# # Query staging on the Pool engine as one full-width masked multiply, plus added same-engine waits in norms, attention and conv-FFN, and separate scratch columns in the sparse-attention input

A Trainium2 kernel in raw Bass, reviewed for correctness before it was run.

## The reference

~~~python
import math
import jax
import jax.numpy as jnp
from jax import lax
import numpy as np
D_MODEL = 1024
BATCH = 1
SEQ = 512
DEPTH = 4
N_MIXERS = 3
N_HEADS = 16
HEAD_DIM = 64
Q_DIM = N_HEADS * HEAD_DIM
N_KV_HEADS = 4
GQA_GROUP = N_HEADS // N_KV_HEADS
WINDOW = 128
BLOCK = 128
GMLP_WIDTH = D_MODEL
GMLP_CHUNK = 128
GMLP_GROUPS = 8
GMLP_GROUP_DIM = GMLP_WIDTH // GMLP_GROUPS
KV_RANK = 128
IDX_HEADS = 8
IDX_DIM = 64
TOPK_MAX = 256
REL_BUCKETS = 32
REL_MAX_DIST = 128
D_FF = 2816
CONV_WIDTH = 3
EPS = 1e-6
SWA_IN = (N_HEADS + 2 * N_KV_HEADS) * HEAD_DIM
DSA_SPLITS = (Q_DIM, Q_DIM + KV_RANK, Q_DIM + KV_RANK + IDX_HEADS * IDX_DIM, Q_DIM + KV_RANK + IDX_HEADS * IDX_DIM + IDX_DIM)
DSA_IN = DSA_SPLITS[3] + IDX_HEADS
kernel_name = 'hybrid_swa_gmlp_dsa_convffn'
def rms_norm(x, g):
    xf = x.astype(jnp.float32)
    y = xf * lax.rsqrt(jnp.mean(xf * xf, axis=-1, keepdims=True) + EPS)
    return (y * g.astype(jnp.float32)).astype(x.dtype)
def layer_norm(x, g, b):
    xf = x.astype(jnp.float32)
    mu = jnp.mean(xf, axis=-1, keepdims=True)
    var = jnp.mean(jnp.square(xf - mu), axis=-1, keepdims=True)
    y = (xf - mu) * lax.rsqrt(var + EPS) * g.astype(jnp.float32) + b.astype(jnp.float32)
    return y.astype(x.dtype)
def rel_bucket(dist):
    max_exact = REL_BUCKETS // 2
    d = jnp.maximum(dist, 0)
    df = jnp.maximum(d, 1).astype(jnp.float32)
    large = max_exact + (jnp.log(df / max_exact) / math.log(REL_MAX_DIST / max_exact) * (REL_BUCKETS - max_exact)).astype(jnp.int32)
    large = jnp.minimum(large, REL_BUCKETS - 1)
    return jnp.where(d < max_exact, d, large)
def to_blocks(t):
    b, s = t.shape[:2]
    return jnp.moveaxis(t.reshape((b, s // BLOCK, BLOCK) + t.shape[2:]), 1, 0)
def from_blocks(t):
    nb, b = t.shape[:2]
    return jnp.moveaxis(t, 0, 1).reshape((b, nb * BLOCK) + t.shape[3:])
def swa_sink_attention(x, w_in, sinks, w_out, rel_bias):
    b, s, _ = x.shape
    nb = s // BLOCK
    q, k, v = jnp.split(x @ w_in, [Q_DIM, Q_DIM + N_KV_HEADS * HEAD_DIM], axis=-1)
    q = q.reshape(b, s, N_KV_HEADS, GQA_GROUP, HEAD_DIM)
    def with_prev(t):
        t = t.reshape(b, nb, BLOCK, N_KV_HEADS, HEAD_DIM)
        prev = jnp.pad(t, ((0, 0), (1, 0), (0, 0), (0, 0), (0, 0)))[:, :-1]
        return jnp.moveaxis(jnp.concatenate([prev, t], axis=2), 1, 0)
    kw, vw = with_prev(k), with_prev(v)
    q_pos = jnp.arange(BLOCK)[:, None] + BLOCK
    k_pos = jnp.arange(2 * BLOCK)[None, :]
    dist = q_pos - k_pos
    band = (dist >= 0) & (dist < WINDOW)
    first = (jnp.arange(nb) == 0)[:, None, None]
    mask = band[None] & ~(first & (k_pos < BLOCK)[None])
    bias = rel_bias[rel_bucket(dist)].astype(jnp.float32)
    bias = bias.reshape(BLOCK, 2 * BLOCK, N_KV_HEADS, GQA_GROUP).transpose(2, 3, 0, 1)
    sink = sinks.astype(jnp.float32).reshape(N_KV_HEADS, GQA_GROUP)[..., None, None]
    scale = HEAD_DIM ** -0.5
    def block_attn(args):
        qb, kb, vb, mb = args
        sc = jnp.einsum('bqkgd,bskd->bkgqs', qb, kb).astype(jnp.float32) * scale + bias
        sc = jnp.where(mb, sc, -jnp.inf)
        m = jnp.maximum(jnp.max(sc, axis=-1, keepdims=True), sink)
        p = jnp.exp(sc - m)
        p = p / (jnp.sum(p, axis=-1, keepdims=True) + jnp.exp(sink - m))
        return jnp.einsum('bkgqs,bskd->bqkgd', p.astype(vb.dtype), vb)
    o = lax.map(block_attn, (to_blocks(q), kw, vw, mask))
    return from_blocks(o).reshape(b, s, Q_DIM) @ w_out
def chunked_gmlp(x, w_in, ln_g, ln_b, w_s, b_s, w_out):
    b, s, _ = x.shape
    nc = s // GMLP_CHUNK
    u, v = jnp.split(jax.nn.gelu(x @ w_in), 2, axis=-1)
    v = layer_norm(v, ln_g, ln_b).reshape(b, nc, GMLP_CHUNK, GMLP_GROUPS, GMLP_GROUP_DIM)
    causal = jnp.tril(jnp.ones((GMLP_CHUNK, GMLP_CHUNK), dtype=bool))
    ws = jnp.where(causal, w_s, jnp.zeros_like(w_s))
    mixed = jnp.einsum('gts,bnsgc->bntgc', ws, v) + b_s.T[:, :, None]
    return (u * mixed.reshape(b, s, GMLP_WIDTH)) @ w_out
def dsa_attention(x, w_in, kv_norm_g, kidx_norm_g, w_uk, w_uv, w_out, rel_bias):
    b, s, _ = x.shape
    top_k = min(TOPK_MAX, s // 4)
    q, c_kv, q_idx, k_idx, w_idx = jnp.split(x @ w_in, list(DSA_SPLITS), axis=-1)
    q = q.reshape(b, s, N_HEADS, HEAD_DIM)
    c_kv = rms_norm(c_kv, kv_norm_g)
    q_abs = jnp.einsum('bshd,rhd->bshr', q, w_uk)
    q_idx = q_idx.reshape(b, s, IDX_HEADS, IDX_DIM)
    k_idx = rms_norm(k_idx, kidx_norm_g)
    w_idx = w_idx * (IDX_HEADS ** -0.5 * IDX_DIM ** -0.5)
    key_pos = jnp.arange(s)
    scale = HEAD_DIM ** -0.5
    def block(args):
        n, qa, qi, wi = args
        q_pos = n * BLOCK + jnp.arange(BLOCK)
        sc = jax.nn.relu(jnp.einsum('bqhd,bsd->bqhs', qi, k_idx))
        sc = jnp.einsum('bqh,bqhs->bqs', wi, sc).astype(jnp.float32)
        sc = jnp.where(key_pos[None, :] <= q_pos[:, None], sc, -jnp.inf)
        _, idx = lax.top_k(sc, top_k)
        c_sel = jax.vmap(lambda c, i: c[i])(c_kv, idx)
        dist = q_pos[None, :, None] - idx
        bias = jnp.moveaxis(rel_bias[rel_bucket(dist)], -1, 1).astype(jnp.float32)
        logits = jnp.einsum('bqhr,bqkr->bhqk', qa, c_sel).astype(jnp.float32) * scale + bias
        logits = jnp.where((dist >= 0)[:, None], logits, -jnp.inf)
        p = jax.nn.softmax(logits, axis=-1).astype(c_sel.dtype)
        return jnp.einsum('bhqk,bqkr->bqhr', p, c_sel)
    nb = s // BLOCK
    o_lat = from_blocks(lax.map(block, (jnp.arange(nb), to_blocks(q_abs), to_blocks(q_idx), to_blocks(w_idx))))
    o = jnp.einsum('bshr,rhd->bshd', o_lat, w_uv).reshape(b, s, Q_DIM)
    return o @ w_out
def conv_ffn(x, w_up, conv_w, conv_b, w_down):
    h = x @ w_up
    ch = h.shape[-1]
    h = lax.conv_general_dilated(h, conv_w[:, None, :], window_strides=(1,), padding=((CONV_WIDTH - 1, 0),), dimension_numbers=('NWC', 'WIO', 'NWC'), feature_group_count=ch) + conv_b
    gate, val = jnp.split(h, 2, axis=-1)
    return (jax.nn.silu(gate) * val) @ w_down
def setup_inputs(seed: int = 0) -> dict:
    key = jax.random.key(seed)
    ks = list(jax.random.split(key, 128))
    def nrm(shape, scale):
        return jax.random.normal(ks.pop(), shape, jnp.float32) * scale
    def gain(n):
        return 1.0 + nrm((n,), 0.02)
    inp = {}
    inp['x'] = nrm((BATCH, SEQ, D_MODEL), 1.0)
    inp['rel_bias'] = nrm((REL_BUCKETS, N_HEADS), 0.5)
    for i in range(DEPTH):
        p = 'l%d_' % i
        inp[p + 'norm_pre_mix'] = gain(D_MODEL)
        inp[p + 'norm_post_mix'] = gain(D_MODEL)
        kind = i % N_MIXERS
        if kind == 0:
            inp[p + 'attn_w_in'] = nrm((D_MODEL, SWA_IN), D_MODEL ** -0.5)
            inp[p + 'attn_sinks'] = nrm((N_HEADS,), 0.5)
            inp[p + 'attn_w_out'] = nrm((Q_DIM, D_MODEL), Q_DIM ** -0.5)
        elif kind == 1:
            inp[p + 'gmlp_w_in'] = nrm((D_MODEL, 2 * GMLP_WIDTH), D_MODEL ** -0.5)
            inp[p + 'gmlp_ln_g'] = gain(GMLP_WIDTH)
            inp[p + 'gmlp_ln_b'] = nrm((GMLP_WIDTH,), 0.02)
            inp[p + 'gmlp_w_s'] = nrm((GMLP_GROUPS, GMLP_CHUNK, GMLP_CHUNK), GMLP_CHUNK ** -0.5)
            inp[p + 'gmlp_b_s'] = 1.0 + nrm((GMLP_GROUPS, GMLP_CHUNK), 0.02)
            inp[p + 'gmlp_w_out'] = nrm((GMLP_WIDTH, D_MODEL), GMLP_WIDTH ** -0.5)
        else:
            inp[p + 'dsa_w_in'] = nrm((D_MODEL, DSA_IN), D_MODEL ** -0.5)
            inp[p + 'dsa_kv_norm'] = gain(KV_RANK)
            inp[p + 'dsa_kidx_norm'] = gain(IDX_DIM)
            inp[p + 'dsa_w_uk'] = nrm((KV_RANK, N_HEADS, HEAD_DIM), KV_RANK ** -0.5)
            inp[p + 'dsa_w_uv'] = nrm((KV_RANK, N_HEADS, HEAD_DIM), KV_RANK ** -0.5)
            inp[p + 'dsa_w_out'] = nrm((Q_DIM, D_MODEL), Q_DIM ** -0.5)
        inp[p + 'norm_pre_ffn'] = gain(D_MODEL)
        inp[p + 'norm_post_ffn'] = gain(D_MODEL)
        inp[p + 'ffn_w_up'] = nrm((D_MODEL, 2 * D_FF), D_MODEL ** -0.5)
        inp[p + 'ffn_conv_w'] = nrm((CONV_WIDTH, 2 * D_FF), CONV_WIDTH ** -0.5)
        inp[p + 'ffn_conv_b'] = nrm((2 * D_FF,), 0.02)
        inp[p + 'ffn_w_down'] = nrm((D_FF, D_MODEL), D_FF ** -0.5)
    return inp
def reference(x, rel_bias,
              l0_norm_pre_mix, l0_norm_post_mix, l0_attn_w_in, l0_attn_sinks, l0_attn_w_out,
              l0_norm_pre_ffn, l0_norm_post_ffn, l0_ffn_w_up, l0_ffn_conv_w, l0_ffn_conv_b, l0_ffn_w_down,
              l1_norm_pre_mix, l1_norm_post_mix, l1_gmlp_w_in, l1_gmlp_ln_g, l1_gmlp_ln_b, l1_gmlp_w_s, l1_gmlp_b_s, l1_gmlp_w_out,
              l1_norm_pre_ffn, l1_norm_post_ffn, l1_ffn_w_up, l1_ffn_conv_w, l1_ffn_conv_b, l1_ffn_w_down,
              l2_norm_pre_mix, l2_norm_post_mix, l2_dsa_w_in, l2_dsa_kv_norm, l2_dsa_kidx_norm, l2_dsa_w_uk, l2_dsa_w_uv, l2_dsa_w_out,
              l2_norm_pre_ffn, l2_norm_post_ffn, l2_ffn_w_up, l2_ffn_conv_w, l2_ffn_conv_b, l2_ffn_w_down,
              l3_norm_pre_mix, l3_norm_post_mix, l3_attn_w_in, l3_attn_sinks, l3_attn_w_out,
              l3_norm_pre_ffn, l3_norm_post_ffn, l3_ffn_w_up, l3_ffn_conv_w, l3_ffn_conv_b, l3_ffn_w_down):
    mixers = [
        (l0_attn_w_in, l0_attn_sinks, l0_attn_w_out),
        (l1_gmlp_w_in, l1_gmlp_ln_g, l1_gmlp_ln_b, l1_gmlp_w_s, l1_gmlp_b_s, l1_gmlp_w_out),
        (l2_dsa_w_in, l2_dsa_kv_norm, l2_dsa_kidx_norm, l2_dsa_w_uk, l2_dsa_w_uv, l2_dsa_w_out),
        (l3_attn_w_in, l3_attn_sinks, l3_attn_w_out),
    ]
    norms = [
        (l0_norm_pre_mix, l0_norm_post_mix, l0_norm_pre_ffn, l0_norm_post_ffn),
        (l1_norm_pre_mix, l1_norm_post_mix, l1_norm_pre_ffn, l1_norm_post_ffn),
        (l2_norm_pre_mix, l2_norm_post_mix, l2_norm_pre_ffn, l2_norm_post_ffn),
        (l3_norm_pre_mix, l3_norm_post_mix, l3_norm_pre_ffn, l3_norm_post_ffn),
    ]
    ffns = [
        (l0_ffn_w_up, l0_ffn_conv_w, l0_ffn_conv_b, l0_ffn_w_down),
        (l1_ffn_w_up, l1_ffn_conv_w, l1_ffn_conv_b, l1_ffn_w_down),
        (l2_ffn_w_up, l2_ffn_conv_w, l2_ffn_conv_b, l2_ffn_w_down),
        (l3_ffn_w_up, l3_ffn_conv_w, l3_ffn_conv_b, l3_ffn_w_down),
    ]
    for i in range(DEPTH):
        pre_mix, post_mix, pre_ffn, post_ffn = norms[i]
        h = rms_norm(x, pre_mix)
        kind = i % N_MIXERS
        if kind == 0:
            m = swa_sink_attention(h, *mixers[i], rel_bias)
        elif kind == 1:
            m = chunked_gmlp(h, *mixers[i])
        else:
            m = dsa_attention(h, *mixers[i], rel_bias)
        x = x + rms_norm(m, post_mix)
        x = x + rms_norm(conv_ffn(rms_norm(x, pre_ffn), *ffns[i]), post_ffn)
    return x
_drawn_inputs = setup_inputs
def setup_inputs(seed=0):
    import zlib
    import numpy as np
    out = dict(_drawn_inputs(seed))
    spreads = {}
    factors = {'l0_attn_sinks': 2.736,
     'l1_gmlp_ln_g': 3.302,
     'l1_gmlp_ln_b': 3.334,
     'l1_gmlp_b_s': 2.727,
     'l1_norm_post_ffn': 2.734,
     'l2_norm_post_mix': 5.353,
     'l2_dsa_kv_norm': 5.234,
     'l2_norm_pre_ffn': 5.07,
     'l2_norm_post_ffn': 7.042,
     'l2_ffn_conv_b': 4.846,
     'l3_norm_pre_mix': 6.759,
     'l3_norm_post_mix': 31.069,
     'l3_attn_sinks': 50.724,
     'l3_norm_pre_ffn': 22.154,
     'l3_norm_post_ffn': 42.908,
     'l3_ffn_conv_b': 21.685}
    for name, (base, spread) in spreads.items():
        noise = np.random.default_rng([zlib.crc32(name.encode()), seed]).standard_normal(out[name].shape)
        drawn = base * np.exp(spread * noise) if base else spread * noise
        out[name] = jnp.asarray(drawn.astype(out[name].dtype))
    for name, factor in factors.items():
        out[name] = (out[name] * factor).astype(out[name].dtype)
    return out
~~~

## The kernel before

This version failed with a data race:

~~~text
RaceCondition: Serialization hazard (Pool instruction with Q7 core 4 reading SBUF partitions 64-79 then Pool instruction with Q7 core 0 reading SBUF partitions 64-79): the earlier instruction is Pool instruction #12 and engine Pool is only synchronized with Pool instructions through #10 when the current instruction issues; two Q7 cores both reading, or both writing, the same 16 SBUF partitions at the same time can corrupt data and hang the Pool engine (seen on trn2 hardware). Make the Pool engine wait for the earlier instruction's completion before it issues the current one.
Earlier instruction:
I-96 :  PL TensorScalarAffineSelect out=[dt.float32@bias_set:[[4096, 128], [256, 16], [1, 128]]] in=[R[Pool_val_-246811958_97], dt.float32@bias_set:[[4096, 128], [256, 16], [1, 128]]] base=0 pattern=[[0, 16], [1, 128]] channel_multiplier=-1 compare_op=AluOpType.is_gt fill_value=nan  update:S[bias_ready]++1
Current instruction:
I-103 :  PL TensorCopy wait:S[consts_made]>=5 out=[dt.float32@q_stage_set+65664:[[1024, 64], [1, 128]]] in=[dt.float32@act_set+794624:[[12288, 64], [1, 128]]]  update:S[q_staged]++1
~~~

Parts that the change does not touch are left out, as marked.

~~~python
import math
from contextlib import ExitStack
import numpy as np
import concourse.bass as bass
from concourse import mybir
P = 128
D = 1024
SEQ = 512
DEPTH = 4
KT = D // P
TT = SEQ // P
HEADS = 16
HD = 64
KV_HEADS = 4
PAIRS = HEADS // 2
FF = 2816
FFT = FF // P
GROUPS = 8
IDX_HEADS = 8
TOPK = 128
BUCKETS = 32
MAX_DIST = 128
EPS = 1e-6
RING = 4
RAW = 2
AHEAD = RING
KINDS = [i % 3 for i in range(DEPTH)]
IN_SLABS = {0: 12, 1: 16, 2: 16}
OUT_SLABS = D // P
UP_SLABS = 2 * FFT
LAYER_SLABS = [IN_SLABS[k] + OUT_SLABS + UP_SLABS + FFT for k in KINDS]
BASE = [sum(LAYER_SLABS[:i]) for i in range(DEPTH)]
SLABS = sum(LAYER_SLABS)
UNITS = PAIRS * TT
ATT = {0: 0, 2: 1, 3: 2}
MASKED = -1.0e30
FUTURE = -1.0e38
TAKEN = -3.0e38
REV = 384
# ... lines 40 to 47 left out
def build(nc, slabs, x_in, gains, conv, sinks, rel_bias, onehot, wsT, ln_g, ln_b, b_s, kv_g, kidx_g, out):
    f32, f32r, bf16 = mybir.dt.float32, mybir.dt.float32r, mybir.dt.bfloat16
    ALU = mybir.AluOpType
    ACT = mybir.ActivationFunctionType
    AX = mybir.AxisListType
    bias_dram = nc.dram_tensor("bias_dram", [P, HEADS, 2 * P], f32, kind="Internal").ap()
    bias_rows = nc.dram_tensor("bias_rows", [HEADS, REV], f32, kind="Internal").ap()
    with ExitStack() as ctx:
        def sb(name, shape, dt=f32):
            return ctx.enter_context(nc.sbuf_tensor(name, shape, dt))
        def sem(name):
            return ctx.enter_context(nc.semaphore(name))
        raw = sb("raw", [P, RAW, D])
        w_hi = sb("w_hi", [P, RING, D], f32r)
        w_lo = sb("w_lo", [P, RING, D], f32r)
        x = sb("x", [P, TT, D])
        h_hi = sb("h_hi", [P, KT, SEQ], f32r)
        h_lo = sb("h_lo", [P, KT, SEQ], f32r)
        act = sb("act", [P, 24, SEQ])
        a_hi = sb("a_hi", [P, 2, SEQ], f32r)
        a_lo = sb("a_lo", [P, 2, SEQ], f32r)
        vbuf = sb("vbuf", [P, TT, D])
        work = sb("work", [P, 4, D])
        bias = sb("bias", [P, HEADS, 2 * P])
        g_post = sb("g_post", [P, D])
        g_pre = sb("g_pre", [P, D])
        conv_sb = sb("conv_sb", [P, DEPTH, UP_SLABS, 4])
        q_stage = sb("q_stage", [P, TT, 2, P])
        mask = sb("mask", [P, TT - 1, SEQ], bf16)
        ident = sb("ident", [P, P])
        ident16 = sb("ident16", [P, P], bf16)
        sink_sb = sb("sink_sb", [P, 2, HEADS])
        nsink = sb("nsink", [P, 2, HEADS])
        kv_gain = sb("kv_gain", [P, P])
        kidx_gain = sb("kidx_gain", [P, HD])
        rb_sb = sb("rb_sb", [BUCKETS, HEADS])
        ss = sb("ss", [P, 16])
        ms = sb("ms", [P, 16])
        rt = sb("rt", [P, 16])
        rinv = sb("rinv", [P, 16])
        mx = sb("mx", [P, 2, 2])
        negm = sb("negm", [P, 2, 2])
        es_in = sb("es_in", [P, 2, 2])
        es = sb("es", [P, 2, 2])
# ... lines 92 to 95 left out
        wi = sb("wi", [P, TT, IDX_HEADS])
        top8 = sb("top8", [P, TT - 1, 8])
        bnst = sb("bnst", [P, TT, 2, 6])
        bnag = sb("bnag", [P, TT, 2])
        ps = ctx.enter_context(nc.psum_tensor("ps", [P, 8, SEQ], f32))
        raw_in = [sem(f"raw_in{r}") for r in range(RAW)]
        hi_made = sem("hi_made")
        lo_made = sem("lo_made")
        w_used = sem("w_used")
        x_loaded = sem("x_loaded")
        consts_in = sem("consts_in")
        rows_in = sem("rows_in")
        gains_in = sem("gains_in")
        layer_in = sem("layer_in")
        consts_made = sem("consts_made")
        rows_mm = sem("rows_mm")
        rows_sb = sem("rows_sb")
        rows_out = sem("rows_out")
        bias_in = sem("bias_in")
        bias_ready = sem("bias_ready")
        nsink_made = sem("nsink_made")
        m_done = sem("m_done")
        post_ss = sem("post_ss")
        post_ms = sem("post_ms")
        post_rt = sem("post_rt")
        post_r = sem("post_r")
        post_y = sem("post_y")
        x_new = sem("x_new")
        pre_ss = sem("pre_ss")
        pre_ms = sem("pre_ms")
        pre_rt = sem("pre_rt")
# ... lines 127 to 132 left out
        tap1 = sem("tap1")
        tap0 = sem("tap0")
        silu_done = sem("silu_done")
        gated = sem("gated")
# ... lines 137 to 139 left out
        q_ev = sem("q_ev")
        q_staged = sem("q_staged")
        s_done = sem("s_done")
        s_added = sem("s_added")
# ... lines 144 to 189 left out
        K_AT, Q_AT, QI_AT, SC_AT, KI_AT = 8, 16, 0, 4, 7
        WS = act[:, 8:10, :].rearrange("p a (g t) -> p (a g) t", t=P)
        LNG = act[:, 10:12, :]
        LNB = act[:, 12:14, :]
        BS = act[:, 14:16, :].rearrange("p a (g t) -> p (a g) t", t=P)
        U_AT = 16
        EXTRA = 5
        def two(ap):
            return ap.rearrange("p (a b) -> p a b", a=2)
        def toks(t):
            return slice(t * P, (t + 1) * P)
        def lagged(i, j, lag):
            j -= lag
            if j < 0:
                if isinstance(i, int) and i == 0:
                    return None
                return i - 1, j + 2 * TT
# ... lines 207 to 211 left out
        BODIES = PAIRS // 2
        block = ctx.enter_context(nc.Block())
        @block.sync
        def _(sp):
            for r in range(RAW):
                sp.dma_start(raw[:, r, :], slabs[r]).then_inc(raw_in[r], 16)
            with sp.Fori(1, SLABS // RAW) as i:
                for r in range(RAW):
                    sp.wait_ge(lo_made, RAW * i + (r - RAW + 1))
                    sp.dma_start(raw[:, r, :], slabs[RAW * i + r]).then_inc(raw_in[r], 16)
            sp.wait_ge(out_done, 16 * TT)
        @block.gpsimd
        def _(pool):
            pool.memset(ident[:, :], 0.0).then_inc(consts_made, 1)
            pool.memset(ident16[:, :], 0.0).then_inc(consts_made, 1)
            pool.memset(q_stage[:, :, :, :], 0.0).then_inc(consts_made, 1)
            pool.wait_ge(consts_made, 3)
            for m in (ident, ident16):
                pool.affine_select(out=m[:, :], in_=m[:, :], compare_op=ALU.not_equal, fill=1.0, base=0,
                                   pattern=[[-1, P]], channel_multiplier=1).then_inc(consts_made, 1)
            def mask_bias(a, kind):
                pool.wait_ge(bias_in, 16 * (a + 1))
                cur = bias[:, :, P:2 * P]
                pool.affine_select(out=cur, in_=cur, compare_op=ALU.is_ge, fill=MASKED, base=0,
                                   pattern=[[0, HEADS], [-1, P]], channel_multiplier=1).then_inc(bias_ready, 1)
                prev = bias[:, :, 0:P]
                if kind == 0:
                    pool.affine_select(out=prev, in_=prev, compare_op=ALU.is_gt, fill=MASKED, base=0,
                                       pattern=[[0, HEADS], [1, P]], channel_multiplier=-1).then_inc(bias_ready, 1)
            def stage_queries(a):
                pool.wait_ge(q_ev, PAIRS * (a + 1))
                def body(i, first):
                    for j in range(2 * TT):
                        b = j % TT
                        if not (first and j < TT):
                            pool.wait_ge(s_done, unit_no(a, i, j) - TT + 1)
                        for e in range(2):
                            pool.wait_ge(consts_made, 5)
                            c = pool.tensor_copy(q_stage[HD * e:HD * e + HD, b, e, :],
                                                 act[HD * e:HD * e + HD, 2 * i + (Q_AT + j // TT), toks(b)])
                        c.then_inc(q_staged, 1)
                body(0, True)
                with pool.Fori(1, BODIES) as i:
                    body(i, False)
            for L, kind in enumerate(KINDS):
                if kind == 1:
                    pool.wait_ge(layer_in, 64)
                    pool.affine_select(out=WS, in_=WS, compare_op=ALU.is_ge, fill=0.0, base=0,
                                       pattern=[[0, GROUPS], [1, P]], channel_multiplier=-1).then_inc(ws_masked, 1)
                else:
                    mask_bias(ATT[L], kind)
                if kind == 2:
                    for b in range(1, TT):
                        pool.wait_ge(isc_sum, IDX_HEADS * b)
                        last = act[:, SC_AT + b - 1, toks(b)]
                        pool.affine_select(out=last, in_=last, compare_op=ALU.is_ge, fill=FUTURE, base=0,
                                           pattern=[[-1, P]], channel_multiplier=1).then_inc(isc_causal, 1)
                if kind != 1:
                    stage_queries(ATT[L])
        @block.scalar
        def _(sc):
            def split_hi(c, i=0):
                if isinstance(i, int) and c + 4 * i >= SLABS:
                    return
                sc.wait_ge(raw_in[c % RAW], 32 * i + 16 * (c // RAW + 1))
                if not (isinstance(i, int) and c + 4 * i < RING):
                    sc.wait_ge(w_used, 4 * i + (c - RING + 1))
                sc.activation(w_hi[:, c % RING, :], raw[:, c % RAW, :], ACT.Copy).then_inc(hi_made, 1)
# ... lines 280 to 285 left out
            def load_bias(a):
                if a == 0:
                    sc.wait_ge(rows_sb, 1)
                    sc.dma_start(bias_rows, work[0:HEADS, 3, 0:REV]).then_inc(rows_out, 16)
                    sc.wait_ge(rows_out, 16)
                    rows = bass.AP(bias_rows.tensor, P - 1, [[REV, HEADS], [-1, P], [1, 2 * P]])
                    sc.dma_start(bias_dram.rearrange("q h s -> h q s"), rows).then_inc(rows_out, 16)
                    sc.wait_ge(rows_out, 32)
                sc.dma_start(bias[:, :, :], bias_dram).then_inc(bias_in, 16)
            def norms(k, n_last):
                post, pre = k > 0, k < 2 * DEPTH
                def sq_post(t):
                    if t < TT - 1:
                        sc.wait_ge(m_done, (TT - 1) * (k - 1) + t + 1)
                    else:
                        sc.wait_ge(w_used, n_last + 1)
                    sc.activation(two(work[:, 1, :]), ps[:, 2 * t:2 * t + 2, :], ACT.Square,
                                  accum_out=ss[:, t:t + 1]).then_inc(post_ss, 1)
                def root_post(t):
                    sc.wait_ge(post_ms, TT * (k - 1) + t + 1)
                    sc.activation(rt[:, t:t + 1], ms[:, t:t + 1], ACT.Sqrt).then_inc(post_rt, 1)
                def sq_pre(t):
                    if post:
                        sc.wait_ge(x_new, TT * (k - 1) + t + 1)
                    else:
                        sc.wait_ge(x_loaded, 16 * TT)
                    sc.activation(work[:, 1, :], x[:, t, :], ACT.Square,
                                  accum_out=ss[:, 4 + t:5 + t]).then_inc(pre_ss, 1)
                def root_pre(t):
                    sc.wait_ge(pre_ms, TT * k + t + 1)
                    sc.activation(rt[:, 4 + t:5 + t], ms[:, 4 + t:5 + t], ACT.Sqrt).then_inc(pre_rt, 1)
                def hi(t):
                    sc.wait_ge(xn_T, TT * k + t + 1)
                    sc.activation(h_hi[:, :, toks(t)], ps[:, 2 * t:2 * t + 2, :].rearrange(
                        "p a (k t) -> p (a k) t", t=P), ACT.Copy).then_inc(h_hi_made, 1)
                if post:
                    sq_post(0)
                for s in range(TT + 3):
                    if post and s + 1 < TT:
                        sq_post(s + 1)
                    if post and s < TT:
                        root_post(s)
                    if pre and 0 <= s - 3 < TT:
                        hi(s - 3)
                    if pre and 0 <= s - 2 < TT:
                        root_pre(s - 2)
                    if pre and 0 <= s - 1 < TT:
                        sq_pre(s - 1)
                    if not pre and 0 <= s - 1 < TT:
                        sc.wait_ge(x_new, TT * (k - 1) + s)
                        sc.dma_start(out[0, toks(s - 1), :], x[:, s - 1, :]).then_inc(out_done, 16)
            def down(n0, tiles, ready, r0):
                def a_part(c, i=0):
                    sc.wait_ge(ready, 4 * i + (r0 + c + 1))
                    if not (isinstance(i, int) and 4 * i + c < 2):
                        sc.wait_ge(w_used, 4 * i + (n0 + c - 1))
                    sc.wait_ge(consts_in, 16 * EXTRA)
                    sc.activation(a_hi[:, c % 2, :], act[:, 4 * i + c, :], ACT.Copy).then_inc(a_hi_made, 1)
                a_part(0)
                a_part(1)
# ... lines 346 to 358 left out
            def attention(L):
                a, kind = ATT[L], KINDS[L]
                def evac_pT(i, j):
# ... lines 362 to 364 left out
                    if not (isinstance(i, int) and i == 0 and j < 2):
                        sc.wait_ge(o_done, u - 1)
                    sc.activation(work[:, 2 + par, 0:w], ps[:, 4, 0:w], ACT.Copy).then_inc(pT_ev0, 1)
                def exps(i, j):
                    u, b, par = unit_no(a, i, j), j % TT, j % 2
# ... lines 370 to 378 left out
                def evac_oT(i, j):
                    u = unit_no(a, i, j)
                    sc.wait_ge(oT_done, u + 1)
                    sc.wait_ge(consts_in, 16 * EXTRA)
                    sc.activation(act[:, 2 * i + j // TT, :], ps[:, 7, :], ACT.Copy).then_inc(oT_ev, 1)
                def step(i, j, fresh=True):
                    if (v := lagged(i, j, 2)) and (fresh or j < 2):
# ... lines 386 to 397 left out
            def swa_in(L):
# ... lines 399 to 401 left out
                for m in range(PAIRS):
                    sc.wait_ge(w_used, n + 4 + m + 1)
                    sc.activation(act[:, Q_AT + m, :], ps[:, 4 + m % 4, :], ACT.Copy, scale=HD ** -0.5).then_inc(q_ev, 1)
                    split_hi(n + 4 + m + AHEAD)
            def gmlp_in(L):
# ... lines 407 to 412 left out
                                  ACT.Gelu_apprx_tanh).then_inc(v_ev, 1)
                    split_hi(n + 2 * p + AHEAD)
                    split_hi(n + 2 * p + 1 + AHEAD)
                for g in range(GROUPS):
                    sc.wait_ge(w_used, n + 8 + g + 1)
                    sc.activation(act[:, U_AT + g, :], ps[:, g % 4, :], ACT.Gelu_apprx_tanh).then_inc(u_ev, 1)
                    if g == 3:
                        sc.wait_ge(bn_ms, 1)
                        sc.activation(rt[:, 8:8 + TT], ms[:, 8:8 + TT], ACT.Sqrt).then_inc(bn_rt, 1)
                    split_hi(n + 8 + g + AHEAD)
            def dsa_in(L):
                n, a = BASE[L], ATT[L]
                sc.wait_ge(w_used, n + 2)
                pin = ps[:, 0:2, :].rearrange("p a (t c) -> p (a t) c", c=256)
                for t in range(TT):
                    sc.activation(work[:, 1, 0:P], pin[:, t, 0:P], ACT.Square, accum_out=ss[:, 8 + t:9 + t])
                for t in range(TT):
                    last = sc.activation(work[:, 1, 0:HD], pin[:, t, P:P + HD], ACT.Square,
                                         accum_out=ss[:, 12 + t:13 + t])
                last.then_inc(ix_ss, 1)
                sc.wait_ge(ix_ms, 1)
                sc.activation(rt[:, 8:16], ms[:, 8:16], ACT.Sqrt).then_inc(ix_rt, 1)
                split_hi(n + AHEAD)
                split_hi(n + 1 + AHEAD)
                for m in range(IDX_HEADS // 2):
                    sc.wait_ge(w_used, n + 2 + m + 1)
                    sc.activation(act[:, QI_AT + m, :], ps[:, 4 + m, :], ACT.Copy).then_inc(qi_ev, 1)
                    split_hi(n + 2 + m + AHEAD)
                sc.wait_ge(ix_T, 1)
                sc.activation(a_hi[:, 0, :], ps[:, 2, :], ACT.Copy).then_inc(c_hi_made, 1)
                for r in range((TT - 1) * IDX_HEADS):
                    w = (r // IDX_HEADS + 2) * P
                    sc.wait_ge(isc_mm, r + 1)
                    if r >= 2:
                        sc.wait_ge(isc_sum, r - 1)
                    sc.activation(work[:, 1, SEQ * (r % 2):SEQ * (r % 2) + w], ps[:, 4 + r % 4, 0:w],
                                  ACT.Relu).then_inc(isc_relu, 1)
                for o in range(16):
                    if o % 8 == 7:
                        sc.wait_ge(w_used, n + 6 + o // 8 + 1)
                    else:
                        sc.wait_ge(kvp_mm, o // 8 * 7 + o % 8 + 1)
                    dst = act[:, K_AT + o, :] if o < 8 else vbuf[:, (o - 8) // 2, (o % 2) * SEQ:(o % 2 + 1) * SEQ]
                    sc.activation(dst, ps[:, o % 4, :], ACT.Copy).then_inc(kvp_ev, 1)
                    if o % 8 == 7:
                        split_hi(n + 6 + o // 8 + AHEAD)
                for m in range(PAIRS):
                    sc.wait_ge(w_used, n + 8 + m + 1)
                    sc.activation(act[:, Q_AT + m, :], ps[:, 4 + m % 4, :], ACT.Copy, scale=HD ** -0.5).then_inc(q_ev, 1)
                    split_hi(n + 8 + m + AHEAD)
            def ffn_up(L, n0):
                def pair(c, i=0):
# ... lines 465 to 475 left out
                    split_hi(n0 + 2 * c + 1 + AHEAD, i)
                    sc.wait_ge(tap0, 4 * i + (UP_SLABS * L + 2 * c + 1))
                    sc.activation(work[:, par, 0:SEQ], work[:, par, 0:SEQ], ACT.Silu).then_inc(silu_done, 1)
                for c in range(2):
                    pair(c)
# ... lines 481 to 483 left out
            for t in range(TT):
                sc.dma_start(x[:, t, :], x_in[0, toks(t), :]).then_inc(x_loaded, 16)
            sc.dma_start(rb_sb[:, :], rel_bias).then_inc(rows_in, 16)
            sc.dma_start(work[0:BUCKETS, 2, 0:REV], onehot).then_inc(rows_in, 16)
            sc.dma_start(conv_sb[:, :, :, :], conv).then_inc(consts_in, 16)
            for s in range(2):
# ... lines 490 to 526 left out
        def _(ve):
# ... lines 528 to 533 left out
            def norms(k):
# ... lines 535 to 538 left out
                else:
                    ve.wait_ge(gains_in, 32 * k + (16 if pre else 0))
                def ms_post(t):
                    ve.wait_ge(post_ss, p0 + t + 1)
                    ve.tensor_scalar(ms[:, t:t + 1], ss[:, t:t + 1], 1.0 / D, EPS, ALU.mult, ALU.add).then_inc(post_ms, 1)
                def add(t):
                    ve.wait_ge(post_rt, p0 + t + 1)
                    ve.reciprocal(rinv[:, t:t + 1], rt[:, t:t + 1]).then_inc(post_r, 1)
                    ve.wait_ge(post_r, p0 + t + 1)
                    ve.scalar_tensor_tensor(two(work[:, 0, :]), ps[:, 2 * t:2 * t + 2, :], rinv[:, t:t + 1],
                                            two(g_post[:, :]), ALU.mult, ALU.mult).then_inc(post_y, 1)
                    ve.wait_ge(post_y, p0 + t + 1)
                    ve.tensor_tensor(x[:, t, :], x[:, t, :], work[:, 0, :], ALU.add).then_inc(x_new, 1)
                def ms_pre(t):
                    ve.wait_ge(pre_ss, q0 + t + 1)
                    ve.tensor_scalar(ms[:, 4 + t:5 + t], ss[:, 4 + t:5 + t], 1.0 / D, EPS,
                                     ALU.mult, ALU.add).then_inc(pre_ms, 1)
                def norm(t):
                    ve.wait_ge(pre_rt, q0 + t + 1)
                    ve.reciprocal(rinv[:, 4 + t:5 + t], rt[:, 4 + t:5 + t]).then_inc(pre_r, 1)
                    ve.wait_ge(pre_r, q0 + t + 1)
                    ve.scalar_tensor_tensor(work[:, 2 + t % 2, :], x[:, t, :], rinv[:, 4 + t:5 + t], g_pre[:, :],
                                            ALU.mult, ALU.mult).then_inc(xn_made, 1)
                def lo(t):
                    ve.wait_ge(h_hi_made, q0 + t + 1)
                    ve.tensor_tensor(h_lo[:, :, toks(t)], ps[:, 2 * t:2 * t + 2, :].rearrange(
                        "p a (k t) -> p (a k) t", t=P), h_hi[:, :, toks(t)].bitcast(f32), ALU.subtract).then_inc(h_made, 1)
                for s in range(TT + 3):
                    if post and s < TT:
# ... lines 568 to 596 left out
            def attention(L):
                a, kind = ATT[L], KINDS[L]
                def softmax_in(i, j):
# ... lines 600 to 606 left out
                    if not (isinstance(i, int) and i == 0 and j < 2):
                        ve.wait_ge(pT_done, u - 1)
                    ve.wait_ge(bias_ready, BIAS_READY[a])
                    last = ve.tensor_tensor(s[:, :, tail:w], ps[:, 2 * par:2 * par + 2, tail:w],
                                            bias[:, bass.ds(h, 2), 2 * P - near:2 * P], ALU.add)
                    if tail:
                        last = ve.tensor_tensor(s[:, :, 0:tail], ps[:, 2 * par:2 * par + 2, 0:tail],
                                                bias[:, bass.ds(h, 2), 0:1].to_broadcast([P, 2, tail]), ALU.add)
                    last.then_inc(s_added, 1)
                    ve.wait_ge(s_added, u + 1)
                    ve.tensor_reduce(mx[:, par, :], s[:, :, 0:w], AX.X, ALU.max).then_inc(s_max, 1)
                    ve.wait_ge(s_max, u + 1)
                    if kind == 0:
# ... lines 620 to 622 left out
                        ve.scalar_tensor_tensor(negm[:, par, :], mx[:, par, :], -1.0, nsink[:, w0, bass.ds(h, 2)],
                                                ALU.mult, ALU.min).then_inc(negm_made, 1)
                        ve.wait_ge(negm_made, v + 1)
                        ve.tensor_tensor(es_in[:, par, :], negm[:, par, :], sink_sb[:, w0, bass.ds(h, 2)],
                                         ALU.add).then_inc(sm_ready, 1)
                    else:
                        ve.tensor_scalar(negm[:, par, :], mx[:, par, :], -1.0, None, ALU.mult).then_inc(sm_ready, 1)
                def evac_pT(i, j):
                    u, b, par = unit_no(a, i, j), j % TT, j % 2
                    w = len(keys(kind, b)) * P
                    ve.wait_ge(pT_done, u + 1)
                    if not (isinstance(i, int) and i == 0 and j < 2):
                        ve.wait_ge(o_done, u - 1)
                    ve.tensor_copy(work[:, 2 + par, SEQ:SEQ + w], ps[:, 5, 0:w]).then_inc(pT_ev1, 1)
                def denominators(i, j):
                    u, par = unit_no(a, i, j), j % 2
                    ve.wait_ge(p_made, u + 1)
                    if kind == 0:
                        ve.tensor_tensor(dsum[:, par, :], den[:, par, :], es[:, par, :], ALU.add).then_inc(dsum_made, 1)
                        ve.wait_ge(dsum_made, unit_no(ATT[L] // 2, i, j) + 1)
                        ve.reciprocal(rden[:, par, :], dsum[:, par, :]).then_inc(rden_made, 1)
                    else:
                        ve.reciprocal(rden[:, par, :], den[:, par, :]).then_inc(rden_made, 1)
                def evac_o(i, j):
                    u, par = unit_no(a, i, j), j % 2
                    ve.wait_ge(o_done, u + 1)
                    ve.wait_ge(rden_made, u + 1)
                    if not (isinstance(i, int) and i == 0 and j < 2):
                        ve.wait_ge(oT_done, u - 1)
                    ve.tensor_tensor(o_sb[:, par, :].rearrange("p (e d) -> p e d", e=2),
                                     ps[:, 6, 0:P].rearrange("p (e d) -> p e d", e=2),
                                     rden[:, par, :].unsqueeze(2).to_broadcast([P, 2, HD]), ALU.mult).then_inc(o_ev, 1)
                def step(i, j, fresh=True):
                    if fresh:
                        softmax_in(i, j)
                    if (v := lagged(i, j, 2)) and (fresh or j < 2):
                        evac_pT(*v)
                    if (v := lagged(i, j, 3)) and (fresh or j < 3):
# ... lines 661 to 686 left out
            def gmlp_in(L):
# ... lines 688 to 700 left out
                ve.wait_ge(bn2, 1)
                ve.tensor_scalar(ms[:, 8:8 + TT], bnag[:, :, 1], 1.0, EPS, ALU.mult, ALU.add).then_inc(bn_ms, 1)
                for g in range(4):
                    split_lo(n + 8 + g + AHEAD)
# ... lines 705 to 707 left out
                for t in range(TT):
                    ve.tensor_scalar(vbuf[:, t, :], vbuf[:, t, :], bnag[:, t, 0:1], rinv[:, 8 + t:9 + t],
                                     ALU.subtract, ALU.mult).then_inc(ln1, 1)
                ve.wait_ge(layer_in, 64)
                for t in range(TT):
                    ve.wait_ge(ln1, t + 1)
                    ve.tensor_tensor(two(vbuf[:, t, :]), two(vbuf[:, t, :]), LNG, ALU.mult).then_inc(ln2, 1)
                for t in range(TT):
                    ve.wait_ge(ln2, t + 1)
# ... lines 717 to 719 left out
                for g in range(GROUPS):
                    tmp = work[:, 0, SEQ * (g % 2):SEQ * (g % 2) + SEQ]
                    ve.wait_ge(mix_done, g + 1)
                    ve.tensor_tensor(tmp.rearrange("p (n t) -> p n t", t=P),
                                     ps[:, 4 + g % 4, :].rearrange("p (n t) -> p n t", t=P),
                                     BS[:, g:g + 1, :].to_broadcast([P, TT, P]), ALU.add).then_inc(mix_b, 1)
                    ve.wait_ge(mix_b, g + 1)
                    ve.wait_ge(u_ev, g + 1)
                    ve.tensor_tensor(act[:, g, :], tmp, act[:, U_AT + g, :], ALU.mult).then_inc(mix_u, 1)
            def dsa_in(L):
                n, a = BASE[L], ATT[L]
# ... lines 731 to 734 left out
                ve.tensor_scalar(ms[:, 8:12], ss[:, 8:12], 1.0 / P, EPS, ALU.mult, ALU.add)
                ve.tensor_scalar(ms[:, 12:16], ss[:, 12:16], 1.0 / HD, EPS, ALU.mult, ALU.add).then_inc(ix_ms, 1)
                ve.tensor_scalar(wi[:, :, :], pin[:, :, P + HD:P + HD + IDX_HEADS],
                                 IDX_HEADS ** -0.5 * HD ** -0.5, None, ALU.mult)
# ... lines 739 to 755 left out
                for r in range((TT - 1) * IDX_HEADS):
# ... lines 757 to 760 left out
                    if h == 0:
                        ve.tensor_scalar(score, relu, wi[:, b, 0:1], None, ALU.mult).then_inc(isc_sum, 1)
                    else:
                        ve.wait_ge(isc_sum, r)
# ... lines 765 to 768 left out
                for k in range(rounds):
                    for b in range(1, TT):
                        if k:
                            ve.wait_ge(top_rep, (k - 1) * (TT - 1) + b)
                        ve.max(top8[:, b - 1, :], act[:, SC_AT + b - 1, 0:(b + 1) * P]).then_inc(top_max, 1)
                    for b in range(1, TT):
                        score = act[:, SC_AT + b - 1, 0:(b + 1) * P]
                        ve.wait_ge(top_max, k * (TT - 1) + b)
                        ve.match_replace(score, top8[:, b - 1, :], score, TAKEN).then_inc(top_rep, 1)
                    if k < 10:
                        split_lo(n + 6 + k + AHEAD)
                for b in range(1, TT):
                    ve.wait_ge(top_rep, (rounds - 1) * (TT - 1) + b)
                    ve.tensor_scalar(mask[:, b - 1, 0:(b + 1) * P], act[:, SC_AT + b - 1, 0:(b + 1) * P],
                                     0.5 * (FUTURE + TAKEN), MASKED, ALU.is_gt, ALU.mult).then_inc(mask_made, 1)
            def ffn_up(L, n0):
                def pair(c, i=0):
                    par = c % 2
                    u0 = 4 * i + (UP_SLABS * L + 2 * c)
                    for tap, done, before, sh in ((1, tap1, tap2, 1), (0, tap0, tap1, 2)):
                        for e in range(2):
                            y = work[:, par, e * SEQ + sh:(e + 1) * SEQ]
                            t = 4 * i + (2 * c + e)
                            ve.wait_ge(before, u0 + e + 1)
                            ve.scalar_tensor_tensor(y, ps[:, 2 * par + e, 0:SEQ - sh], conv_sb[:, L, t, tap:tap + 1], y,
                                                    ALU.mult, ALU.add).then_inc(done, 1)
                    split_lo(n0 + 2 * c + AHEAD, i)
                    split_lo(n0 + 2 * c + 1 + AHEAD, i)
                    ve.wait_ge(silu_done, 2 * i + (FFT * L + c + 1))
                    ve.tensor_tensor(act[:, 2 * i + c, :], work[:, par, 0:SEQ], work[:, par, SEQ:D],
                                     ALU.mult).then_inc(gated, 1)
                for c in range(2):
                    pair(c)
                with ve.Fori(1, FFT // 2) as i:
                    for c in range(2):
                        pair(c, i)
            ve.wait_ge(rows_mm, 1)
            ve.tensor_copy(work[0:HEADS, 3, 0:REV], ps[0:HEADS, 0, 0:REV]).then_inc(rows_sb, 1)
            ve.wait_ge(consts_in, 16 * EXTRA)
            ve.tensor_scalar(nsink[:, :, :], sink_sb[:, :, :], -1.0, None, ALU.mult).then_inc(nsink_made, 1)
            for c in range(RING):
                split_lo(c)
            ve.wait_ge(rows_out, 16)
            norms(0)
            for L, kind in enumerate(KINDS):
                n1 = BASE[L] + IN_SLABS[kind]
                n2 = n1 + OUT_SLABS
                if kind == 1:
                    gmlp_in(L)
                else:
                    (swa_in if kind == 0 else dsa_in)(L)
                    attention(L)
# ... lines 821 to 828 left out
        def _(pe):
# ... lines 830 to 883 left out
            def attention(L):
                a, kind = ATT[L], KINDS[L]
                kv_there = (mask_made, TT - 1) if kind == 2 else (kv_ready, a // 2 + 1)
                def scores(i, j):
                    u, b, par = unit_no(a, i, j), j % TT, j % 2
                    t0, w = keys(kind, b)[0], len(keys(kind, b)) * P
                    kv = i if kind == 0 else 2 * i + j // TT
                    pe.wait_ge(q_staged, u + 1)
                    if not (isinstance(i, int) and i == 0 and j < 2):
                        pe.wait_ge(s_added, u - 1)
# ... lines 894 to 913 left out
                def values(i, j):
# ... lines 915 to 918 left out
                    if not (isinstance(i, int) and i == 0 and j < 1):
                        pe.wait_ge(o_ev, u)
                    pe.wait_ge(*kv_there)
                    for e in range(2):
# ... lines 923 to 928 left out
                def out_T(i, j):
                    u, b, par = unit_no(a, i, j), j % TT, j % 2
                    pe.wait_ge(o_ev, u + 1)
                    if b == 0 and not (isinstance(i, int) and i == 0 and j < TT):
                        pe.wait_ge(oT_ev, 2 * i + (PAIRS * a + j // TT))
                    pe.transpose(ps[:, 7, toks(b)], o_sb[:, par, :], ident[:, :]).then_inc(oT_done, 1)
                def step(i, j, fresh=True):
                    if fresh:
# ... lines 937 to 982 left out
            def dsa_in(L):
# ... lines 984 to 995 left out
                for r in range((TT - 1) * IDX_HEADS):
# ... lines 997 to 1000 left out
                    pe.matmul(ps[:, 4 + r % 4, 0:(b + 1) * P], act[e:e + HD, QI_AT + h // 2, toks(b)],
                              act[e:e + HD, KI_AT, 0:(b + 1) * P], start=True, stop=True).then_inc(isc_mm, 1)
                for o in range(16):
                    slab, m = n + 6 + o // 8, o % 8
# ... lines 1005 to 1013 left out
                    else:
                        cols = slice((m % 2) * SEQ, (m % 2 + 1) * SEQ)
                        parts = [(a_hi[:, 0, toks(m // 2)], w_hi[:, s, cols]), (a_hi[:, 0, toks(m // 2)], w_lo[:, s, cols]),
                                 (a_lo[:, 0, toks(m // 2)], w_hi[:, s, cols])]
                    for q, (lhs, rhs) in enumerate(parts):
                        last = pe.matmul(ps[:, o % 4, :], lhs, rhs, start=q == 0, stop=q == 2)
# ... lines 1020 to 1028 left out
            def ffn_up(L, n0):
                def pair(c, i=0):
                    par = c % 2
                    if not (isinstance(i, int) and i == 0):
                        pe.wait_ge(tap0, 4 * i + (UP_SLABS * L + 2 * c - 2))
                    forward(n0 + 2 * c, i, 2 * par)
                    forward(n0 + 2 * c + 1, i, 2 * par + 1)
                for c in range(2):
                    pair(c)
                with pe.Fori(1, FFT // 2) as i:
                    for c in range(2):
                        pair(c, i)
            pe.wait_ge(rows_in, 32)
            pe.matmul(ps[0:HEADS, 0, 0:REV], rb_sb[:, :], work[0:BUCKETS, 2, 0:REV], start=True, stop=True)\
              .then_inc(rows_mm, 1)
            pe.wait_ge(consts_made, 5)
            pe.wait_ge(rows_sb, 1)
            norms(0)
            for L, kind in enumerate(KINDS):
                n1 = BASE[L] + IN_SLABS[kind]
                n2 = n1 + OUT_SLABS
                (swa_in, gmlp_in, dsa_in)[kind](L)
                if kind == 1:
                    pe.wait_ge(mix_u, GROUPS)
                else:
                    attention(L)
                down(n1, OUT_SLABS, 30 * L)
                norms(2 * L + 1)
                ffn_up(L, n2)
                pe.wait_ge(tap0, UP_SLABS * (L + 1))
                down(n2 + UP_SLABS, FFT, 30 * L + OUT_SLABS)
                if L + 1 < DEPTH:
                    norms(2 * L + 2)
BIAS_READY = [2, 3, 5]
# ... lines 1063 to 1103 left out
def kernel(**inputs):
# ... lines 1105 to 1108 left out
    args = [nc.dram_tensor(n, a.shape, mybir.dt.from_np(a.dtype), kind="ExternalInput").ap() for n, a in arrays.items()]
    out = nc.dram_tensor("out", (1, SEQ, D), mybir.dt.float32, kind="ExternalOutput").ap()
# ... lines 1111 to 1114 left out
~~~

## The change

The zero-padded query pairs for the score matmuls are now built by one 128-partition Pool `tensor_tensor` per unit. It multiplies a broadcast query tile by a 0/1 table, `halves`, that the Vector engine fills once, and it replaces two 64-partition copies into a pre-zeroed buffer. Every Pool instruction then gives each Q7 core its own sixteen partitions. Further waits order reuse of scratch and small buffers within one engine: the squares in the norms, `rden` in attention, the gated product in the FFN and the second bias select. The sparse-attention squares get separate scratch columns.

~~~diff
--- before.py
+++ after.py
@@ -72,8 +72,9 @@
         g_post = sb("g_post", [P, D])
         g_pre = sb("g_pre", [P, D])
         conv_sb = sb("conv_sb", [P, DEPTH, UP_SLABS, 4])
         q_stage = sb("q_stage", [P, TT, 2, P])
+        halves = sb("halves", [P, 2, P])
         mask = sb("mask", [P, TT - 1, SEQ], bf16)
         ident = sb("ident", [P, P])
         ident16 = sb("ident16", [P, P], bf16)
         sink_sb = sb("sink_sb", [P, 2, HEADS])
@@ -107,8 +108,10 @@
         rows_in = sem("rows_in")
         gains_in = sem("gains_in")
         layer_in = sem("layer_in")
         consts_made = sem("consts_made")
+        halves_made = sem("halves_made")
+        halves_zero = sem("halves_zero")
         rows_mm = sem("rows_mm")
         rows_sb = sem("rows_sb")
         rows_out = sem("rows_out")
         bias_in = sem("bias_in")
@@ -223,10 +226,9 @@
         @block.gpsimd
         def _(pool):
             pool.memset(ident[:, :], 0.0).then_inc(consts_made, 1)
             pool.memset(ident16[:, :], 0.0).then_inc(consts_made, 1)
-            pool.memset(q_stage[:, :, :, :], 0.0).then_inc(consts_made, 1)
-            pool.wait_ge(consts_made, 3)
+            pool.wait_ge(consts_made, 2)
             for m in (ident, ident16):
                 pool.affine_select(out=m[:, :], in_=m[:, :], compare_op=ALU.not_equal, fill=1.0, base=0,
                                    pattern=[[-1, P]], channel_multiplier=1).then_inc(consts_made, 1)
             def mask_bias(a, kind):
@@ -235,22 +237,23 @@
                 pool.affine_select(out=cur, in_=cur, compare_op=ALU.is_ge, fill=MASKED, base=0,
                                    pattern=[[0, HEADS], [-1, P]], channel_multiplier=1).then_inc(bias_ready, 1)
                 prev = bias[:, :, 0:P]
                 if kind == 0:
+                    pool.wait_ge(bias_ready, BIAS_READY[a] - 1)
                     pool.affine_select(out=prev, in_=prev, compare_op=ALU.is_gt, fill=MASKED, base=0,
                                        pattern=[[0, HEADS], [1, P]], channel_multiplier=-1).then_inc(bias_ready, 1)
             def stage_queries(a):
+                pool.wait_ge(halves_made, 1)
                 pool.wait_ge(q_ev, PAIRS * (a + 1))
                 def body(i, first):
                     for j in range(2 * TT):
                         b = j % TT
                         if not (first and j < TT):
                             pool.wait_ge(s_done, unit_no(a, i, j) - TT + 1)
-                        for e in range(2):
-                            pool.wait_ge(consts_made, 5)
-                            c = pool.tensor_copy(q_stage[HD * e:HD * e + HD, b, e, :],
-                                                 act[HD * e:HD * e + HD, 2 * i + (Q_AT + j // TT), toks(b)])
-                        c.then_inc(q_staged, 1)
+                        pool.wait_ge(halves_made, 1)
+                        pool.tensor_tensor(q_stage[:, b, :, :],
+                                           act[:, 2 * i + (Q_AT + j // TT), toks(b)].unsqueeze(1).to_broadcast([P, 2, P]),
+                                           halves[:, :, :], ALU.mult).then_inc(q_staged, 1)
                 body(0, True)
                 with pool.Fori(1, BODIES) as i:
                     body(i, False)
             for L, kind in enumerate(KINDS):
@@ -298,8 +301,12 @@
                     if t < TT - 1:
                         sc.wait_ge(m_done, (TT - 1) * (k - 1) + t + 1)
                     else:
                         sc.wait_ge(w_used, n_last + 1)
+                    if t == TT - 1 and pre:
+                        sc.wait_ge(pre_ss, TT * k + 1)
+                    elif t > 0:
+                        sc.wait_ge(post_ss, TT * (k - 1) + t)
                     sc.activation(two(work[:, 1, :]), ps[:, 2 * t:2 * t + 2, :], ACT.Square,
                                   accum_out=ss[:, t:t + 1]).then_inc(post_ss, 1)
                 def root_post(t):
                     sc.wait_ge(post_ms, TT * (k - 1) + t + 1)
@@ -308,8 +315,12 @@
                     if post:
                         sc.wait_ge(x_new, TT * (k - 1) + t + 1)
                     else:
                         sc.wait_ge(x_loaded, 16 * TT)
+                    if post and t + 2 < TT:
+                        sc.wait_ge(post_ss, TT * (k - 1) + t + 3)
+                    elif t > 0:
+                        sc.wait_ge(pre_ss, TT * k + t)
                     sc.activation(work[:, 1, :], x[:, t, :], ACT.Square,
                                   accum_out=ss[:, 4 + t:5 + t]).then_inc(pre_ss, 1)
                 def root_pre(t):
                     sc.wait_ge(pre_ms, TT * k + t + 1)
@@ -424,11 +435,11 @@
                 n, a = BASE[L], ATT[L]
                 sc.wait_ge(w_used, n + 2)
                 pin = ps[:, 0:2, :].rearrange("p a (t c) -> p (a t) c", c=256)
                 for t in range(TT):
-                    sc.activation(work[:, 1, 0:P], pin[:, t, 0:P], ACT.Square, accum_out=ss[:, 8 + t:9 + t])
+                    sc.activation(work[:, 1, toks(t)], pin[:, t, 0:P], ACT.Square, accum_out=ss[:, 8 + t:9 + t])
                 for t in range(TT):
-                    last = sc.activation(work[:, 1, 0:HD], pin[:, t, P:P + HD], ACT.Square,
+                    last = sc.activation(work[:, 1, SEQ + HD * t:SEQ + HD * t + HD], pin[:, t, P:P + HD], ACT.Square,
                                          accum_out=ss[:, 12 + t:13 + t])
                 last.then_inc(ix_ss, 1)
                 sc.wait_ge(ix_ms, 1)
                 sc.activation(rt[:, 8:16], ms[:, 8:16], ACT.Sqrt).then_inc(ix_rt, 1)
@@ -641,8 +652,10 @@
                         ve.tensor_tensor(dsum[:, par, :], den[:, par, :], es[:, par, :], ALU.add).then_inc(dsum_made, 1)
                         ve.wait_ge(dsum_made, unit_no(ATT[L] // 2, i, j) + 1)
                         ve.reciprocal(rden[:, par, :], dsum[:, par, :]).then_inc(rden_made, 1)
                     else:
+                        if not (isinstance(i, int) and i == 0 and j < 2):
+                            ve.wait_ge(o_ev, u - 1)
                         ve.reciprocal(rden[:, par, :], den[:, par, :]).then_inc(rden_made, 1)
                 def evac_o(i, j):
                     u, par = unit_no(a, i, j), j % 2
                     ve.wait_ge(o_done, u + 1)
@@ -794,15 +807,20 @@
                                                     ALU.mult, ALU.add).then_inc(done, 1)
                     split_lo(n0 + 2 * c + AHEAD, i)
                     split_lo(n0 + 2 * c + 1 + AHEAD, i)
                     ve.wait_ge(silu_done, 2 * i + (FFT * L + c + 1))
+                    ve.wait_ge(tap0, u0 + 2)
                     ve.tensor_tensor(act[:, 2 * i + c, :], work[:, par, 0:SEQ], work[:, par, SEQ:D],
                                      ALU.mult).then_inc(gated, 1)
                 for c in range(2):
                     pair(c)
                 with ve.Fori(1, FFT // 2) as i:
                     for c in range(2):
                         pair(c, i)
+            ve.memset(halves[:, :, :], 0.0).then_inc(halves_zero, 1)
+            ve.wait_ge(halves_zero, 1)
+            ve.memset(halves[0:HD, 0, :], 1.0)
+            ve.memset(halves[HD:P, 1, :], 1.0).then_inc(halves_made, 1)
             ve.wait_ge(rows_mm, 1)
             ve.tensor_copy(work[0:HEADS, 3, 0:REV], ps[0:HEADS, 0, 0:REV]).then_inc(rows_sb, 1)
             ve.wait_ge(consts_in, 16 * EXTRA)
             ve.tensor_scalar(nsink[:, :, :], sink_sb[:, :, :], -1.0, None, ALU.mult).then_inc(nsink_made, 1)
@@ -1040,9 +1058,9 @@
                         pair(c, i)
             pe.wait_ge(rows_in, 32)
             pe.matmul(ps[0:HEADS, 0, 0:REV], rb_sb[:, :], work[0:BUCKETS, 2, 0:REV], start=True, stop=True)\
               .then_inc(rows_mm, 1)
-            pe.wait_ge(consts_made, 5)
+            pe.wait_ge(consts_made, 4)
             pe.wait_ge(rows_sb, 1)
             norms(0)
             for L, kind in enumerate(KINDS):
                 n1 = BASE[L] + IN_SLABS[kind]
~~~

## The check

The check is the build for the chip, then a run in the instruction-level simulator with its race detector on. The run must end, and the outputs must be finite and agree with the reference within bounds. The ways it can end:

A. it passes
B. a data race: two accesses to the same memory (SBUF, PSUM or DRAM) that nothing orders, a PSUM bank conflict among them
C. a semaphore race: a wait that different increments can meet, or an increment or clear that is not ordered with a wait and can change what the wait sees
D. deadlock or hang: instructions wait on each other for ever, whether the build finds the cycle, the simulator stops, or the run times out
E. NaN or inf turns up in an output or on the way
F. wrong values: finite, but they differ from the reference by more than the check allows
G. a read of memory that was never written or still holds another tile's data, or an access out of bounds
H. the build refuses the kernel: no space, an operand or instruction that the hardware rules do not allow, or a check of the builder such as low-precision accumulation
I. the chip stops the program with an error

## The review, before the run

**Pool cores.** The old fault came from a 64-partition copy starting at partition 64, which core 0 served while core 4 still read those partitions. The Trainium skill ("GPSIMD Engine Reference") says each core starts the next instruction when its own share is done. Every visible Pool instruction (memsets, `affine_select`s, the new `tensor_tensor`) now covers all 128 partitions from 0, so core k stays on its own sixteen. Closed.

**`halves`.** The Vector engine zeroes it, waits `halves_zero` at 1, then writes two disjoint blocks of ones. Only the second increments `halves_made`. The old race message counts synchronization "through #10", a prefix in engine order, so that increment covers both writes. Pool waits for it before each use. The memsets depend on nothing, so no cycle arises.

**`q_stage`.** The initial memset is gone, but each multiply writes all of `q_stage[:, b, :, :]`. The zero half is 0 times a finite query, and the other half is exact.
- PE waits `q_staged` at u+1, and there is one increment per unit as before.
- Slot reuse waits `s_done` at u-3, which is scores(u-4) with four slots.
- The first four units of a later attention are covered by `q_ev` at 8(a+1), which sits behind later PE work.
- The broadcast input is [128, 2, 128], which matches the other operands.

**`consts_made`.** Two memsets and two selects make 4, and the waits are 2 and 4. A leftover wait for 5 in unseen code would hang. The visible uses were all updated.

**`bias_ready`.** Totals are 2, 3, 5. The new wait is 1 for a=0 and 4 for a=2, each met by the select just before it.

**Norm squares.** Writers of `work[:, 1, :]` run post0, post1, post2, pre0, post3, pre1, pre2, pre3.
- post1 and post2 wait `post_ss` at 4(k-1)+1 and +2.
- pre0 waits +3, post3 waits `pre_ss` at 4k+1, and pre1 waits `post_ss` at 4(k-1)+4.
- pre2 and pre3 wait `pre_ss` at 4k+2 and 4k+3.
- Each names the direct predecessor, already issued. k=0 and k=8 take the other branches with correct counts.

**Sparse-attention squares.** Columns 0–511 and 512–767 no longer overlap. The later Relu writes come after `ix_ms`, which needs `ix_ss`.

**`rden`.** For kind 2, `o_ev` at u-1 is evac_o(u-2), the last reader of that parity. Double buffering already required it to come earlier in program order. Kind 0 gets the same order from `dsum_made`.

**FFN.** `silu_done` proves only tap0 of the gate half. `tap0` at `u0 + 2` adds the value half, incremented earlier in the same `pair`. No deadlock.

**Other same-engine reuse.** `work[:, 0, :]` in `add` is protected by the `post_r` wait of the next tile. gmlp's `tmp` is protected by the `mix_b` wait of the next group. `top8` is protected by `top_rep`. `norm(t)` overwrites `work[:, 2 + t % 2, :]` only after `root_pre(t)`, which follows `hi(t-1)` and hence `xn_T`.

**PSUM.** Scores use banks 0–3 behind `s_added`, bank 6 is behind `o_ev`, and bank 7 behind `oT_ev`. FFN pairs wait `tap0` for the pair two back. No bank assignment changed.

**Space.** Visible buffers came to about 213 KiB per partition before and about 214 KiB now. That exceeds the usual 208 KiB usable figure in the Trainium skill ("SBUF — State Buffer"), yet the earlier version built. One KiB more should fit under 224 KiB.

**Least trust.** The attention pipeline past its first staged query deserves the least trust. The last run stopped there, so the epilogue, the layer-2 selection and the later bias reload have no evidence from that run, and parts are unseen. A remaining data race there is the main alternative, then a numeric miss.

Chances: A 62, B 19, C 2, D 4, E 1, F 6, G 2, H 3, I 1.

Forecast: A.

## The result

The version passed the check.

## Why

**The fault of the earlier run is removed by shape.** The message names core 4 reading partitions 64–79, then core 0 reading the same ones. The later instruction is the first staged unit's `e=1` copy. Its output offset 65664 is 64·1024 + 128, and its input offset 794624 is 64·12288 + 16·512. A 64-partition operand starting at partition 64 was served there by core 0.

The new multiply writes `q_stage[:, b, :, :]` from partition 0 over all 128, as do the visible selects and memsets. Each core therefore stays on its own sixteen partitions. The half-height writes still exist, as `ve.memset(halves[HD:P, 1, :], 1.0)`, but they sit on the Vector engine. The same memset on Pool with no wait before it could have brought the hazard back (not run).

**`halves`.** The zero fill and the ones overlap. `ve.wait_ge(halves_zero, 1)` orders them, and `pool.wait_ge(halves_made, 1)` orders the reader. Only the second block of ones increments. That suffices under in-order prefix tracking, which the old message shows for Pool in "through #10".

**`q_stage`.** The initial memset could go because each multiply writes both halves in full. Slot reuse keeps `pool.wait_ge(s_done, unit_no(a, i, j) - TT + 1)`. One `q_staged` increment per unit still matches PE's wait for u+1.

**`consts_made`.** Increments fell from five to four: two memsets and two selects. PE's wait fell with them, to `pe.wait_ge(consts_made, 4)`. Left at 5, PE would have waited for ever (not run).

**Norm squares.** All write `work[:, 1, :]`, in the order post0, post1, post2, pre0, post3, pre1, pre2, pre3. Each new wait names the square issued directly before it: post3 waits for `pre_ss` at 4k+1, and pre1 for `post_ss` at 4(k-1)+4. Naming a square issued later would have deadlocked ScalarE (not run).

**Sparse-attention squares.** No wait was added. The outputs moved to disjoint columns: 0–511 through `toks(t)`, and 512–767 from `SEQ + HD * t`.

**FFN product.** `silu_done` implies only the gate half's `tap0`. `ve.wait_ge(tap0, u0 + 2)` adds the value half. Both increments come earlier in the same `pair`, and `4 * i` in `u0` matches four increments per trip.

**`rden`.** For the sparse layer, `ve.wait_ge(o_ev, u - 1)` is met by the evacuation of unit u-2, the last reader of that parity.

**Bias selects.** The new wait is 1 for a=0 and 4 for a=2, each the count after the select just before it. The totals in `BIAS_READY` are still 2, 3, 5.

**Not settled.** The earlier run stopped at one report, so only the Pool hazard is shown to have been real. No run goes past that report without the other added waits, so it is open which of those reached only later the detector needed. The bias selects touch disjoint columns with the same core mapping, so that wait may be spare. The margin to the numeric bounds is not shown.

## On a chip

The pass does not show how close the ScalarE functions come to the simulator's on silicon. The Trainium skill ("ScalarE: Activation LUTs") describes table fits with per-function error budgets, a loose one for square root, and every norm here uses `ACT.Sqrt`. Whether such differences could move the layer-2 top-k selection or push an output past the bounds is not shown.

## The review in hindsight

The review forecast A, and the version passed. The deciding step was "Every visible Pool instruction (memsets, `affine_select`s, the new `tensor_tensor`) now covers all 128 partitions from 0, so core k stays on its own sixteen." It removes the reported hazard for the whole instruction stream rather than for the reported pair alone.

The second useful step was writing out the issue order of the eight squares and checking that each wait names its direct predecessor. Among the squares of one `norms` call, that settles both the race and the chance of a self-deadlock.

The space paragraph was right but rested on the earlier build. Its own sum lay above the usable figure it cited, and it ended on "should fit under 224 KiB". The earlier build made the conclusion likely, and the pass confirms it.

It named the attention pipeline past the first staged query as least trusted. That was reasonable, since the earlier run had stopped there, and no fault appeared.

## What to carry to other kernels

On the Pool engine, compare the start partition and height of instructions that no completion wait separates, adjacent or not. By the old message, partitions 64–79 were served by core 4 in an operand starting at 0 and by core 0 in one starting at 64, so two instructions can clash with no data dependency between them. Here, giving every Pool instruction the full 128 partitions from 0 removed that clash without a wait on the earlier select. Data dependencies, and Pool instructions that read partitions another core wrote, still have to be checked for their own waits.

When an increment is removed, recount every wait on that semaphore on every engine. When a wait is added on the same engine, write out the issue order and check that the awaited instruction comes earlier.
